# A change to a kernel

A Trainium2 kernel in Tile. Each change is traced through the code before it is run; then its result is given, and at the end why.

## The inputs

From the reference program:

~~~python
D_MODEL = 1024
BATCH = 1
SEQ = 256
DEPTH = 2
HEAD_DIM = 64
A_HEADS = 8
A_KV_HEADS = 2
A_GROUP = A_HEADS // A_KV_HEADS
A_WINDOW = 128
A_BLOCK = 128
A_BAND_BLOCKS = 3
B_HEADS = 8
GRID_W = 64
B_MAX_ROWS = 8
B_WIN_C = 16
B_QBLOCK_C = 16
B_KBAND_C = 32
FFN_HIDDEN = -(-8 * D_MODEL // (3 * 256)) * 256
ROPE_THETA = 10000.0
EPS = 1e-6
NEG = -1e30
A_Q_W = A_HEADS * HEAD_DIM
A_KV_W = A_KV_HEADS * HEAD_DIM
B_W = B_HEADS * HEAD_DIM
IN_WIDTHS = [A_Q_W, A_KV_W, A_KV_W, B_W, B_W, B_W, D_MODEL, D_MODEL]
IN_COLS = sum(IN_WIDTHS)
IN_SPLITS = np.cumsum(IN_WIDTHS)[:-1].tolist()
N_HEADS_A = 8
HEAD_DIM_A = 64
D_A = N_HEADS_A * HEAD_DIM_A
ATTN_PATTERNS = ((128, 1), (512, 4), (2048, 16))
ATTN_BLOCK = 128
NUM_BUCKETS = 32
MAX_DISTANCE = 2048
N_HEADS_M = 4
HEAD_DIM_M = 128
D_M = N_HEADS_M * HEAD_DIM_M
CONV_K = 4
MLSTM_CHUNK = 128
P_IN = 3 * D_A + 2 * D_M
D_FF = 2816
N_EXPERTS = 8
TOP_K = 2
D_FF_E = 3584
N_DENSE = (DEPTH + 1) // 2
N_MOE = DEPTH // 2
def setup_inputs(seed=0):
    out = dict(first_inputs(seed))
    for name, value in second_inputs(seed + 1).items():
        if name != "x":
            out[name + "_2"] = value
    return out
def setup_inputs(seed=0):
    import zlib
    import numpy as np
    out = dict(_drawn_inputs(seed))
    spreads = {}
    factors = {'attn_norm_g': 7.415,
     'q_norm_a': 8.0,
     'k_norm_a': 8.0,
     'sink_a': 8.0,
     'q_norm_b': 8.0,
     'k_norm_b': 8.0,
     'rel_bias_b': 2.836,
     'rel_bias_2': 3.507,
     'b_gate_2': 8.0,
     'conv_b_2': 8.0,
     'm_norm_g_2': 25.453,
     'router_b_2': 8.0}
    for name, (base, spread) in spreads.items():
        noise = np.random.default_rng([zlib.crc32(name.encode()), seed]).standard_normal(out[name].shape)
        drawn = base * np.exp(spread * noise) if base else spread * noise
        out[name] = __import__('jax').numpy.asarray(drawn.astype(out[name].dtype))
    for name, factor in factors.items():
        out[name] = (out[name] * factor).astype(out[name].dtype)
    return out
~~~

## The kernel

This version passes the check below. Parts that the changes do not touch are left out, as marked.

~~~python
import contextlib
import math
import numpy as np
import concourse.bass as bass
import concourse.tile as tile
from concourse import mybir
F32 = mybir.dt.float32
F32R = mybir.dt.float32r
I32 = mybir.dt.int32
BF16 = mybir.dt.bfloat16
AF = mybir.ActivationFunctionType
ALU = mybir.AluOpType
AX = mybir.AxisListType
S, D, NL, FF, FE, NE = 256, 1024, 2, 2816, 3584, 8
NEG = -1e30
ALPHA = (2.0 * NL) ** 0.25
TWO_PI = 2.0 * math.pi
# ... lines 18 to 24 left out
_SEG = [6, 4, 4]
_RANK = [0, 4, 1, 5, 2, 6, 3, 7]
_SMALL = 64
_ROOMS = [_SMALL if r > 3 else 128 for r in _RANK]
# ... lines 29 to 44 left out
def _constants():
# ... lines 46 to 49 left out
    key = np.arange(S)[None, :]
# ... lines 51 to 65 left out
    got = []
    for group, where in ((cols, False), (early, True)):
        at = 0
# ... lines 69 to 71 left out
        got.append(np.concatenate(list(group.values()), axis=1).astype(np.float32))
# ... lines 73 to 97 left out
class Weights:
# ... lines 99 to 101 left out
    def add(self, blocks, w, e, raw):
        name = "wpre" if e is None else "wexp"
        per, sub = 2048 // w, 1024 // w
        for i in range(0, len(blocks), per):
            part = blocks[i : i + per]
            n = len(part)
            key = (name, e)
# ... lines 109 to 113 left out
class Stream:
# ... lines 115 to 118 left out
        self.done, self.held, self.lead, self.free = -1, True, _AHEAD, set()
        self.slots, last, used = [], {}, {}
# ... lines 121 to 134 left out
    def room(self, a, n, w):
# ... lines 136 to 143 left out
        at = 2048 * int(a)
        return [k.wide[:, at : at + n * w].rearrange("p (n w) -> p n w", w=w)], n
    def load(self, upto):
        k = self.k
        while self.loaded < len(self.order.pieces) and (self.loaded < upto if upto else self.slots[self.loaded][1] <= self.done):
            if self.held and self.slots[self.loaded][0] == "xT":
                return
            name, e, at, n, w, _ = self.order.pieces[self.loaded]
# ... lines 152 to 198 left out
    def next(self):
        self.used += 1
        self.ahead(max(self.used, min(self.used + self.lead, self.over + _BUFS["wh"])))
        return self.ready.pop(self.used - 1)
    def release(self):
        p, _, _, plain = self.order.parts[self.over]
# ... lines 205 to 211 left out
        self.tiles = None
        self.gens, self.r, self.rh = {}, [None, None], [None, None]
# ... lines 214 to 219 left out
        self.gens[t, n] = None
        self.gens[t, n] = self.k.go(self.make(t, n, self))
# ... lines 222 to 230 left out
class Kernel:
    def __init__(self, tc, io, upto="all", orders=None):
        self.tc, self.nc, self.io = tc, tc.nc, io
# ... lines 234 to 250 left out
    def s2(self, *shape, dt=F32):
        return self.tl(self.work, "s2", [128, *shape], dt)
# ... lines 253 to 256 left out
    def ax(self, *shape):
        return self.tl(self.psum, "ax", [128, *shape])
    def mm(self, *shape):
        return self.tl(self.psum, "mm", [128, *shape])
    def c(self, name):
        a, b, early = _COLS[name]
        return self.early[:, a:b] if early else self.cst[:, a:b]
    def w(self, name, i=0):
        at, n = _ROOM[name]
# ... lines 266 to 268 left out
    def go(self, gen):
        self.side.append(gen)
        self.step(gen)
        return gen
# ... lines 273 to 283 left out
        for _ in range(_WAIT[name]):
            yield
    def until(self, *gens):
        while any(g in self.side for g in gens):
            yield
    def finish(self, *gens):
        for g in gens:
            while g in self.side:
                self.tick()
# ... lines 293 to 309 left out
    def project(self, lhs, nk, cols, done, k0=0, w=512, outer=0):
# ... lines 311 to 313 left out
        def part(t, j, blocks):
# ... lines 315 to 324 left out
        gen = self.parts(nk, w)
        for _ in range(inner):
# ... lines 327 to 330 left out
        rest = []
# ... lines 332 to 337 left out
    def project_T(self, xT, arr, l, c0, done):
# ... lines 339 to 343 left out
        for j, blocks in self.parts(8):
            for c in range(4):
                o = out[c // 2][:, c % 2]
                z = slice(128 * c, 128 * c + 128)
                for i, (wh, wl) in enumerate(blocks):
                    k = j + i
                    kw = dict(skip_group_check=True)
# ... lines 351 to 374 left out
        ps = self.ax(n, 128)
        for i in range(n):
            nc.tensor.transpose(ps[:, i], src(i), self.c("ident"))
# ... lines 378 to 385 left out
        ps = self.ax(n, 128)
        for i in range(n):
            nc.tensor.transpose(ps[:, i], src(i), self.c("ident"))
# ... lines 389 to 415 left out
    def normed(self, g, b, routed=False):
        st = [self.tiny(2, 6) for _ in range(2)]
        def f(t, n, xT):
# ... lines 419 to 426 left out
            mv = self.tiny(2)
            V.bn_aggr(mv, st[t])
            r = self.rstd(mv[:, 1:2], (1,), 1.0, 1e-5)
            Z = [slice(512 * i, 512 * i + 512) for i in range(2)]
# ... lines 431 to 443 left out
        while key not in d:
            yield
    def rope_tables(self):
        nc = self.nc
        pos = self.tiny(2)
        V = nc.gpsimd
# ... lines 450 to 457 left out
        V.tensor_scalar(n, n, MAGIC, None, op0=ALU.subtract)
        V.tensor_scalar(nh, n, 1.0 / 4096, MAGIC, op0=ALU.mult, op1=ALU.add)
        V.tensor_scalar(nh, nh, MAGIC, 4096.0, op0=ALU.subtract, op1=ALU.mult)
        V.tensor_tensor(nl, n, nh, op=ALU.subtract)
        rest, parts = TWO_PI, []
        for _ in range(4):
# ... lines 464 to 472 left out
        V.tensor_scalar(n, n, MAGIC, None, op0=ALU.subtract)
# ... lines 474 to 488 left out
        V = self.nc.vector
# ... lines 490 to 506 left out
        for _ in range(5):
# ... lines 508 to 511 left out
        V = self.nc.vector
# ... lines 513 to 521 left out
        V.tensor_tensor(out, qn, sw, op=ALU.add)
    def scores(self, t, h0, q, k, nk):
        ps = [self.ax(2, nk) for _ in range(2)]
# ... lines 525 to 531 left out
        V = nc.vector
        nt = nk // 128
        ps = self.scores(t, h0, q, k, nk)
# ... lines 535 to 565 left out
                nc.tensor.transpose(pt[:, i], p[:, i], self.c("ident"))
# ... lines 567 to 579 left out
    def attention(self, name, deps, q, k, v, bias, nk, sink, y, beside=None, turn=None):
# ... lines 581 to 585 left out
        live = []
        out, left = {}, {0: 2, 1: 2}
        while jobs or live:
            for item in list(live):
                t, gen = item
# ... lines 591 to 598 left out
            if jobs and self.quads < (_BESIDE if beside in self.side else _QUADS) and self.ticks - self.begun > _APART:
# ... lines 600 to 604 left out
                gen = self.softmax_quad(t, h0, q, k, v, bias, nk(t), sink, *out[t], beside)
# ... lines 606 to 610 left out
    def ffn(self, xT, gate_up, down, first, nxt):
# ... lines 612 to 617 left out
        for seg in (6, 5):
# ... lines 619 to 631 left out
            gens = {}
# ... lines 633 to 642 left out
            last = done + seg == nj
# ... lines 644 to 654 left out
    def branches(self, G, which, l):
        V = self.nc.vector
        for br, (wait, y, arr, side) in enumerate(which):
            def lhs(t, k):
                self.finish(wait)
# ... lines 660 to 683 left out
    def first_block(self, l, xT, nxt, heads):
        nc = self.nc
        V = nc.vector
        io = self.io
# ... lines 688 to 772 left out
        B = self.go(self.attention(
# ... lines 774 to 777 left out
            lambda t, h: bias[:, h, 128 - 128 * t : 384 - 128 * t], lambda t: S, None, yb, turn=turn,
# ... lines 779 to 786 left out
        self.bcast_row(g, io["ffn_g"][l])
# ... lines 788 to 795 left out
    def log_sigmoid(self, f, shape):
        nc = self.nc
        V = nc.vector
        e, z, q, p = [self.tiny(*shape) for _ in range(4)]
        V.tensor_scalar(e, f, -1.0, None, op0=ALU.mult)
        V.tensor_tensor(e, e, f, op=ALU.min)
        nc.scalar.activation(e, e, AF.Exp)
        yield
        V.tensor_scalar(z, e, 2.0, None, op0=ALU.add)
        V.reciprocal(z, z)
        V.tensor_tensor(z, z, e, op=ALU.mult)
        V.tensor_tensor(q, z, z, op=ALU.mult)
# ... lines 808 to 813 left out
        V.tensor_tensor(p, p, z, op=ALU.mult)
        V.tensor_scalar(e, f, 0.0, None, op0=ALU.min)
        V.tensor_tensor(e, e, p, op=ALU.subtract)
        yield
        return e
    def conv(self, ps, taps, h, xx, wait):
        nc = self.nc
        V = nc.vector
        d, th = self.s2(2, S), self.s2(S)
        xm, a = d[:, 0], d[:, 1]
        nc.scalar.copy(xm, ps)
        V.tensor_scalar(a, xm, taps[:, 3:4], taps[:, 4:5], op0=ALU.mult, op1=ALU.add)
        for j in range(1, 4):
            V.scalar_tensor_tensor(a[:, j:S], xm[:, 0 : S - j], taps[:, 3 - j : 4 - j], a[:, j:S], op0=ALU.mult, op1=ALU.add)
        nc.scalar.activation(th, a, AF.Tanh, scale=0.5)
        yield
        V.scalar_tensor_tensor(a, th, 1.0, a, op0=ALU.add, op1=ALU.mult)
        xx[h] = d
    def mlstm(self, l, deps, xx, thz, mg, bif, wif, out):
        nc = self.nc
        V, T = nc.vector, nc.tensor
        sc = 128.0 ** -0.5
        wm = []
        for i in range(3):
            w = self.s2(4, 128)
            nc.gpsimd.dma_start(w, self.io["w_m"][l, :, 4 * i : 4 * i + 4])
            wm.append(w)
        yield from self.until(*deps)
# ... lines 842 to 844 left out
        for h in range(4):
            ps = self.ax(2, S)
            T.matmul(ps[:, 0], wm[0][:, h], xcs[h], start=True, stop=True)
            T.matmul(ps[:, 1], wm[1][:, h], xcs[h], start=True, stop=True)
            d = self.s2(2, S)
# ... lines 850 to 852 left out
        for h0 in range(0, 4, 2):
            ps, d = self.ax(2, S), self.s2(2, S)
            for h in range(2):
                T.matmul(ps[:, h], wm[2][:, h0 + h], xms[h0 + h], start=True, stop=True)
            nc.scalar.copy(d, ps)
            vT += [d[:, 0], d[:, 1]]
            yield from self.wait("m2")
        pst, sums = self.ax(S), self.s2(S)
        for i in range(12):
            g = i % 4
            src = (qk[g][:, 0], qk[g][:, 1], vT[g])[i // 4]
            T.matmul(pst[32 * g : 32 * g + 32], wif[:, i], src, start=i < 4, stop=i >= 8, tile_position=(0, 32 * g))
        nc.scalar.copy(sums, pst)
        yield from self.wait("m16")
        psg = self.ax(2, 8)
        for t in range(2):
            T.matmul(psg[:, t], sums[:, 128 * t : 128 * t + 128], self.c("fold"), start=True, stop=True)
# ... lines 870 to 875 left out
        for t in range(2):
            ps = self.ax(4, 128)
            for h in range(4):
                T.transpose(ps[:, h], vT[h][:, 128 * t : 128 + 128 * t], self.c("ident"))
            d = vv[:, t]
            nc.gpsimd.memset(d[:, :, 128:129], 1.0)
            nc.scalar.copy(d[:, :, 0:128], ps)
            vx.append(d)
            yield from self.wait("m4")
        ps = self.ax(4, 128)
        for h in range(4):
            T.transpose(ps[:, h], qk[h][:, 1, 0:128], self.c("ident"))
        kt = self.s2(4, 128)
        nc.scalar.activation(kt, ps, AF.Copy, scale=sc)
        lf = yield from self.log_sigmoid(gf, (2, 4))
        yield from self.wait("m15")
        ps = self.ax(3, 4)
        for t in range(2):
            T.matmul(ps[:, t], self.c("upper"), lf[:, t], start=True, stop=True)
        T.matmul(ps[:, 2], self.c("ones"), lf[:, 0], start=True, stop=True)
        b, r, mp = self.tiny(3, 4), self.tiny(2, 4), self.tiny(2, 4)
        V.tensor_copy(b, ps)
        V.tensor_tensor(r, gi, b[:, 0:2], op=ALU.subtract)
# ... lines 899 to 901 left out
        for t in range(2):
            z = slice(128 * t, 128 * t + 128)
            mx = self.tiny(4)
            A, W = self.s2(4, 128), self.s2(4, 128)
            ps = self.ax(4, 128)
            for h in range(4):
                T.transpose(ps[:, h], r[:, t, h : h + 1].to_broadcast([128, 128]), self.c("ident"))
# ... lines 909 to 914 left out
            pss = self.ax(4, 128)
            for h in range(4):
                T.matmul(pss[:, h], qk[h][:, 1, z], qk[h][:, 0, z], start=True, stop=True)
            yield from self.wait("m7")
            for h in range(4):
                T.transpose(ps[:, h], mx[:, h : h + 1].to_broadcast([128, 128]), self.c("ident"))
            V.tensor_tensor(A, self.c("cmaskT")[:, None].to_broadcast([128, 4, 128]), ps, op=ALU.subtract)
# ... lines 922 to 928 left out
            if t:
                iw = self.tiny(4)
                V.tensor_tensor(iw, mp[:, 1], mx, op=ALU.subtract)
# ... lines 932 to 936 left out
            for h0 in range(0, 4, 2):
                ps = self.ax(2, 129)
                for h in range(2):
                    T.matmul(ps[:, h], W[:, h0 + h], vx[t][:, h0 + h], start=True, stop=True)
                nc.scalar.copy(num[:, h0 : h0 + 2], ps)
            yield from self.wait("m10")
            if t == 0:
# ... lines 944 to 946 left out
                for h0 in range(0, 4, 2):
                    ps = self.ax(2, 129)
                    for h in range(2):
                        T.matmul(ps[:, h], kt[:, h0 + h], vx[0][:, h0 + h], start=True, stop=True)
                    nc.scalar.copy(C[:, h0 : h0 + 2], ps)
            else:
                for h0 in range(0, 4, 2):
                    ps = self.ax(2, 129)
                    for h in range(2):
                        T.matmul(ps[:, h], qk[h0 + h][:, 0, z], C[:, h0 + h], start=True, stop=True)
# ... lines 957 to 959 left out
            ends.append(self.go(self.mlstm_out(t, num, em, thz[t], mg, out)))
        yield from self.until(*ends)
    def mlstm_out(self, t, num, em, thz, mg, out):
        nc = self.nc
        V = nc.vector
# ... lines 965 to 967 left out
        V.tensor_tensor(den, den, em, op=ALU.max)
        V.reciprocal(den, den)
        y = self.s2(4, 128)
        mv, st = self.tiny(4, 2), self.tl(self.small, "stats", [128, 4, 6])
        V.tensor_tensor(y, num[:, :, 0:128], den[:, :, None].to_broadcast([128, 4, 128]), op=ALU.mult)
        for h in range(4):
            V.bn_stats(st[:, h], y[:, h])
            V.bn_aggr(mv[:, h], st[:, h])
        rs = self.rstd(mv[:, :, 1], (4,), 1.0, 1e-5)
        yield from self.wait("m13")
        for h in range(4):
            V.tensor_scalar(y[:, h], y[:, h], mv[:, h, 0:1], rs[:, h : h + 1], op0=ALU.subtract, op1=ALU.mult)
        f = y.rearrange("p h d -> p (h d)")
        V.tensor_tensor(f, f, mg, op=ALU.mult)
        V.scalar_tensor_tensor(f, thz, 1.0, f, op0=ALU.add, op1=ALU.mult)
# ... lines 983 to 986 left out
    def ln_rows(self, l, i):
        g, b = self.row(D), self.row(D)
        self.bcast_row(g, self.io["ln_g"][l, i])
        self.bcast_row(b, self.io["ln_b"][l, i])
        return g, b
    def second_block(self, l, xT):
        nc, io = self.nc, self.io
        V = nc.vector
        x = self.x
        taps = self.tl(self.small, "taps", [128, 4, 5])
        nc.gpsimd.dma_start(taps, io["taps"][l])
        wif = self.s2(12, 32)
        nc.gpsimd.dma_start(wif, io["w_if"][l])
        bif = self.tl(self.small, "bif", [128, 8])
        self.bcast_row(bif, io["b_if"][l])
        mg = self.w("m_g")
        self.bcast_row(mg, io["m_g"][l])
        if l == 0:
            self.bias2 = self.w("bias").rearrange("p (a b) -> p a b", a=8)
            nc.gpsimd.dma_start(self.bias2, io["bias_d"])
            lc = self.s2(384)
            nc.gpsimd.dma_start(lc, io["lc"])
            nc.gpsimd.tensor_tensor(self.bias2, self.bias2, lc[:, None].to_broadcast([128, 8, 384]), op=ALU.add)
        bias = self.bias2
        G = [self.tl(self.keep, f"gate{t}", [128, 2 * D]) for t in range(2)]
        xx, thz, convs, gates = {}, {}, [], []
        def conv(c, ps):
            for i in range(2):
                convs.append(self.go(self.conv(ps[:, i], taps[:, c + i], c + i, xx, None)))
# ... lines 1016 to 1025 left out
        M = self.go(self.mlstm(l, convs, xx, thz, mg, bif, wif, ym))
        def keep(dst, scale):
            def f(c, ps):
                d = self.s2(2, S)
# ... lines 1030 to 1034 left out
        half = lambda h: slice(64 * (h % 2), 64 * (h % 2) + 64)
        pair = lambda h: (h // 4, h // 2 % 2)
        A = self.go(self.attention(
# ... lines 1038 to 1044 left out
        for n in range(2):
            bg = self.row(D)
            self.bcast_row(bg, io["b_gate"][l, n])
            for j in range(2):
                def gate(t, ps, g, b):
# ... lines 1050 to 1053 left out
                self.project(
                    xT, 8, [("w_gate_2", (l,), at, 512)],
                    lambda t, ps: gates.append(self.go(gate(t, ps, G[t][:, at : at + 512], bg[:, 512 * j : 512 * j + 512]))),
# ... lines 1057 to 1060 left out
        self.late = gates
        self.branches(G, ((A, ya, "w_br_a_2", 0), (M, ym, "w_br_m_2", 1)), l)
        g, b = self.ln_rows(l, 0)
# ... lines 1064 to 1069 left out
            self.project(self.mixed_lhs, 8, [("w_o_2", (l,), 512 * n, 512)], add, outer=4 if n else 0)
        if l % 2 == 0:
            g, b = self.ln_rows(l, 1)
            nxt = Transposed(self, self.normed(g, b))
            self.ffn(xT, (("ffn_w13_2", (l // 2,), 0), ("ffn_w13_2", (l // 2,), FF)), ("ffn_w2_2", (l // 2,)), ALPHA, nxt)
            return nxt
        if self.upto == "pre":
            xT.all()
            for t in range(2):
# ... lines 1079 to 1085 stand in the diff
        for t in range(2):
            mv.append(self.tiny(2))
            V.bn_aggr(mv[t], st[t])
            r.append(self.rstd(mv[t][:, 1:2], (1,), 1.0, 1e-5))
# ... lines 1090 to 1100 stand in the diff
        rw = self.s2(8, 8)
        nc.gpsimd.dma_start(rw, io["router_w"])
        rs = self.tl(self.small, "r_w", [128, 8, 16], F32R)
        nc.scalar.copy(rs[:, :, 0:8], rw)
        V.tensor_tensor(rs[:, :, 8:16], rw, rs[:, :, 0:8].bitcast(F32), op=ALU.subtract)
        rb = self.tl(self.small, "r_b", [16, 1])
        nc.gpsimd.dma_start(rb, io["router_b"])
        self.router = rs, rb
        self.counts = self.tl(self.small, "r_c", [128, 256], BF16)
        nc.gpsimd.tensor_copy(self.counts[:, 0:128], self.c("supper"))
        nc.gpsimd.tensor_copy(self.counts[:, 128:256], self.c("ones"))
    def routed(self, xT):
        nc = self.nc
        T = nc.tensor
        rs, rb = self.router
        ps = self.ax(2, 128)[0:16]
        for i, a in enumerate(xT.parts()):
            for k in range(8):
                T.matmul(ps.rearrange("p t c -> p (t c)"), rs[:, k], a[:, k], start=i == k == 0, stop=i == 1 and k == 7)
        both = self.s2(2, 128)[0:16]
        nc.vector.tensor_scalar(both, ps, rb, None, op0=ALU.add)
        self.logits = self.ax(2, 8)
        for t in range(2):
            T.matmul(self.logits[:, t], both[:, t], self.c("fold")[0:16], start=t == 0, stop=True, skip_group_check=True)
    def split_x(self, t):
# ... lines 1126 to 1129 left out
        nc.scalar.copy(self.xh[:, t], self.x[t])
        nc.vector.tensor_tensor(self.xl[:, t], self.x[t], self.xh[:, t].bitcast(F32), op=ALU.subtract)
    def route(self):
        nc = self.nc
        V, T = nc.vector, nc.tensor
        bc = [128, 2, 8]
        rev = self.c("rev8")[:, None].to_broadcast(bc)
        def top(L):
            v, at, oh = self.tiny(2), self.tiny(2), self.tiny(2, 8)
            V.reduce_max(v, L, axis=AX.X)
            V.tensor_tensor(oh, L, v[:, :, None].to_broadcast(bc), op=ALU.is_equal)
            V.tensor_tensor(oh, oh, rev, op=ALU.mult)
            V.reduce_max(at, oh, axis=AX.X)
            V.tensor_tensor(oh, oh, at[:, :, None].to_broadcast(bc), op=ALU.is_equal)
            return v, oh
        keep = lambda n, dt=F32: self.tl(self.small, n, [128, 2, 8], dt)
        gate, sel, key = keep("r_gate"), keep("r_sel", BF16), keep("r_key")
# ... lines 1147 to 1150 left out
        V.tensor_tensor(sel, o1, o2, op=ALU.add)
        ps = self.ax(3, 8)
        before, ones = self.counts[:, 0:128], self.counts[:, 128:256]
        T.matmul(ps[:, 0], before, sel[:, 0], start=True, stop=True)
        T.matmul(ps[:, 1], ones, sel[:, 0], start=True, stop=False)
        T.matmul(ps[:, 1], before, sel[:, 1], start=False, stop=True)
        V.scalar_tensor_tensor(key, ps[:, 0:2], 1.0, sel, op0=ALU.add, op1=ALU.mult)
        self.gate, self.key = gate, key
        self.most = self.tl(self.small, "r_most", [128, 1], I32)
        self.which = self.tl(self.small, "r_which", [128, 8], I32)
        self.rooms = self.tl(self.small, "r_rooms", [128, 8])
        self.gates, self.keys = keep("r_gates"), keep("r_keys")
        def rest():
            for _ in range(14):
                yield
            e, w = self.tiny(2), self.tiny(2)
            V.tensor_tensor(e, v2, v1, op=ALU.subtract)
# ... lines 1168 to 1173 left out
            V.tensor_tensor(gate, o1, o2, op=ALU.add)
            ps = self.ax(8)
            T.matmul(ps, ones, sel[:, 0], start=True, stop=False)
            T.matmul(ps, ones, sel[:, 1], start=False, stop=True)
            n, rank, over, most, at = self.tiny(8), self.tiny(8), self.tiny(8), self.tiny(1), self.tiny(8)
# ... lines 1179 to 1185 left out
            V.tensor_tensor(over, ps, self.rooms, op=ALU.subtract)
            V.reduce_max(most, over, axis=AX.X)
            V.tensor_scalar(most, most, 256.0, None, op0=ALU.add)
            V.tensor_copy(self.most, most)
# ... lines 1190 to 1195 left out
            V.tensor_copy(self.which, at)
            yield
            both = [128, 2, 8, 8]
            for src, dst in ((key, self.keys), (gate, self.gates)):
                got = self.s2(2, 8, 8)
                V.tensor_tensor(got, place[:, None].to_broadcast(both), src[:, :, None, :].to_broadcast(both), op=ALU.mult)
                V.reduce_sum(dst, got, axis=AX.X)
# ... lines 1203 to 1206 left out
        return rest()
    def place(self, i):
        if i not in self.places:
            self.places[i] = self.nc.values_load(
                self.which[0:1, i : i + 1], engines=(mybir.EngineType.SP,), min_val=0, max_val=NE - 1
            )
        return self.places[i]
    def gather(self, key, got, room=128):
        nc = self.nc
        V, T = nc.vector, nc.tensor
        oh = self.s2(4, 128, dt=F32R)
        for t in range(2):
            V.tensor_scalar(oh[:, t], self.c("iota" if room == 128 else "iota2"), key[:, t], None, op0=ALU.is_equal)
        yield from self.wait("g0")
        rows = []
        for n in range(2):
            ps = self.ax(512)
            z = slice(512 * n, 512 * n + 512)
            i = 0
            for t in range(2):
                for src in (self.xh, self.xl):
                    T.matmul(ps, oh[:, t], src[:, t, z], start=i == 0, stop=i == 3)
                    i += 1
            rows.append(self.s2(512))
            self.evac(rows[n], ps)
            yield
        if room == 128:
            while not self.free:
                yield
            both = self.tl(self.keep, "xTh", [128, 2, 8, 128], F32R)
        else:
            both = self.s2(1, 8, room)
        for n in range(2):
            yield from self.wait("g")
            z = slice(4 * n, 4 * n + 4)
            src = lambda i: rows[n][:, 128 * i : 128 * i + 128]
            if room == 128:
                self.split_T(src, 4, both[:, 0, z], both[:, 1, z])
            else:
                self.to_T(src, 4, both[:, 0, z])
        ps = self.ax(2, 128)
        for t in range(2):
# ... lines 1249 to 1255 stand in the diff
        self.finish(gen)
        oh, xT = (_Nothing(),) * 2 if self.dry else parts
        hT, gens = {}, {}
        many = room == 128
        if many:
            self.free = False
        def hidden_few(j, ps):
            us[j] = self.s2(512)
            nc.scalar.copy(us[j], ps)
# ... lines 1265 to 1267 left out
            got = []
            for i in (j - 1, j):
                ps, u = self.ax(4, 2, room), us.pop(i)
                for c in range(4):
                    T.transpose(ps[:, c].rearrange("p a b -> p (a b)"), u[:, 128 * c : 128 * c + 128], self.c("ident"))
                got.append(ps)
            for i, ps in zip((j - 1, j), got):
                w, d = self.s2(4, room), self.s2(2, 2, room)
                nc.scalar.copy(w, ps[:, :, 0])
# ... lines 1277 to 1282 left out
            nc.scalar.activation(u[:, 0], ps[:, 0:256], AF.Silu)
            V.tensor_tensor(u[:, 1], ps[:, 256:512], u[:, 0], op=ALU.mult)
            yield from self.wait("h")
            d = self.s2(2, 2, 128, dt=F32R)
            self.split_T(lambda i: u[:, 1, 128 * i : 128 * i + 128], 2, d[:, 0], d[:, 1])
            hT[j] = d
        def scatter(ps, rows):
            yh, yl = self.s2(512, dt=F32R), self.s2(512, dt=F32R)
# ... lines 1291 to 1339 stand in the diff
        for seg in _SEG:
            end = done + seg == FE // 256
            for j in range(done, done + seg):
                self.begin([(128 * k, [("exp_w13_2", (0,), 256 * j, 256), ("exp_w13_2", (0,), FE + 256 * j, 256)]) for k in range(8)], e=e, raw=not many)
                ps = self.mm(512)
                for k0, blocks in self.parts(8):
                    for i, b in enumerate(blocks):
                        k = k0 + i
                        if many:
                            self.mac(ps, (xT[:, 0, k], xT[:, 1, k]), b, k == 0, k == 7)
                        else:
                            z = 64 * (k % 2)
                            T.matmul(ps[z : z + 64], xT[:, 0, k], b, start=k < 2, stop=k > 5, tile_position=(0, z))
                    if k == 7:
                        gens[j] = self.go((hidden if many else hidden_few)(j, ps))
                    self.tick()
# ... lines 1356 to 1363 stand in the diff
            for k0, blocks in self.parts(4 * seg):
                for i, b in enumerate(blocks):
                    k, n = 2 * done + (k0 + i) // 2, (k0 + i) % 2
                    self.finish(gens[k // 2 if many else k // 2 | 1])
                    h = hT[k // 2]
                    if many:
                        self.mac(y[n], (h[:, 0, k % 2], h[:, 1, k % 2]), b, k == 0, k == nk - 1)
                    else:
# ... lines 1372 to 1380 stand in the diff
                self.tick()
                self.used()
            done += seg
            yield gens.get("y")
    def moe(self, xT, l):
        nc, tc = self.nc, self.tc
# ... lines 1387 to 1407 stand in the diff
        if not self.dry:
            self.stream.held, self.stream.lead = False, _BUFS["wh"]
            self.stream.load(0)
# ... lines 1411 to 1440 stand in the diff
                    spare = self.tiny(2, 8)
                    V.tensor_copy(spare, a)
                    V.tensor_copy(a[:, :, 0:7], spare[:, :, 1:8])
# ... lines 1444 to 1450 stand in the diff
        self.order = self.orders[1]
        self.stream = None if self.dry else Stream(self, self.order, e)
        yield
        self.order, self.stream = before
    def run(self):
        nc, tc, io = self.nc, self.tc, self.io
        with tc.tile_pool(name="keep", bufs=1) as self.keep, tc.tile_pool(name="ring", bufs=1) as self.ring, \
             tc.tile_pool(name="work", bufs=1) as self.work, tc.tile_pool(name="small", bufs=1) as self.small, \
             tc.tile_pool(name="psum", bufs=4, space=bass.MemoryType.PSUM) as self.psum, tc.manual_schedule():
            self.pos = self.tl(self.small, "posi", [128, 2], I32)
            nc.gpsimd.dma_start(self.pos, io["pos"])
# ... lines 1462 to 1466 left out
            x = io["x"]
            z = [slice(512 * n, 512 * n + 512) for n in range(2)]
            nc.sync.dma_start(self.x[0][:, z[0]], x[0:128, z[0]])
            nc.sync.dma_start(self.cst[:, 0:128], io["cst"][:, 0:128])
            self.between = lambda: self.bcast_row(g[:, z[0]], io["attn_g"][0, z[0]], nc.sync)
# ... lines 1472 to 1474 left out
            self.bcast_row(g[:, z[1]], io["attn_g"][0, z[1]], nc.sync)
# ... lines 1476 to 1478 left out
            nc.sync.dma_start(self.early, io["early"])
            nc.sync.dma_start(self.cst[:, 128:], io["cst"][:, 128:])
# ... lines 1481 to 1494 left out
            self.tables = self.go(self.rope_tables())
            for l in range(NL):
                if l + 1 < NL:
                    g = self.row(D)
                    self.bcast_row(g, io["attn_g"][l + 1])
# ... lines 1500 to 1504 left out
                if self.upto == f"a{l}":
                    xT.all()
                    for t in range(2):
                        nc.sync.dma_start(io["out"][128 * t : 128 * t + 128], self.x[t])
# ... lines 1509 to 1511 left out
            self.finish(*self.side)
def _bias_b(rb):
# ... lines 1514 to 1522 left out
    at = np.where(valid, dr * rb.shape[3] + np.clip(dc, 0, 30), n)
    flat = np.concatenate([rb.reshape(2, 8, n), np.full((2, 8, 1), NEG, np.float32)], axis=2)
    got = flat[:, :, at]
    return np.ascontiguousarray(got.transpose(0, 2, 1, 3, 4)).reshape(2, 128, 8 * 6 * 64)
# ... lines 1527 to 1533 left out
def _small(inp):
    a = {}
    a["x"] = inp["x"].reshape(S, D)
    a["pos"] = inp["positions"].reshape(2, 128).T
# ... lines 1538 to 1557 left out
def _pack(out, order, inp, name, e):
    for n, at_e, at, nb, w, part in order.pieces:
        if (n, at_e) != (name, e):
            continue
        rows = []
        for k0, cols in part:
            rows.append(np.concatenate([inp[r[0]][r[1]][k0 : k0 + 128, r[2] : r[2] + r[3]] for r in cols], axis=1))
        block = np.concatenate(rows, axis=1)
        out[at : at + block.size] = block.reshape(-1)
def build(inp, upto="all"):
# ... lines 1568 to 1570 left out
    io = {k: nc.dram_tensor(f"in_{k}", v.shape, mybir.dt.from_np(v.dtype), kind="ExternalInput").ap() for k, v in arrays.items()}
    sizes = {"wpre": (sum(int(np.prod(inp[k].shape)) for k in _PRE),), "wexp": (NE, 3 * D * FE)}
    for k, shape in sizes.items():
        io[k] = nc.dram_tensor(f"in_{k}", shape, F32, kind="ExternalInput").ap()
    io["out"] = nc.dram_tensor("out_0_dram", (S, D), F32, kind="ExternalOutput").ap()
    dry = Kernel(_Nothing(), {k: _Nothing() for k in io}, upto)
    dry.run()
    with tile.TileContext(nc) as tc:
        Kernel(tc, io, upto, dry.orders).run()
# ... lines 1580 to 1582 left out
    for e in range(NE):
        _pack(arrays["wexp"][e], dry.orders[0], {n: inp[n][:, e] for n in ("exp_w13_2", "exp_w2_2")}, "wexp", 0)
    return nc, {f"in_{k}": v for k, v in arrays.items()}
def kernel(**inputs):
# ... lines 1587 to 1589 left out
    return r.results[0]["out_0_dram"].reshape(1, S, D)
~~~

## The check

Each version is built for the chip and then run in the instruction-level simulator with its race detector on. The run must end, and the outputs must be finite and agree with the reference within bounds. A version can fail by a data race, a semaphore race, a deadlock, NaN or inf, wrong values, a read of memory that it has not written, or a refusal by the build. The simulator fills memory that was never written with NaN and refuses most reads of bytes that still belong to an earlier tile. Tile gives a tile its slot at its first write; tiles of one tag take their slots in the order in which the code first writes them, while other ready work may be reordered; a deadlock over slots is found when the kernel is built.

## Change 1, to the kernel above

~~~diff
--- before.py
+++ after.py
@@ -1079,7 +1079,7 @@
                 nc.sync.dma_start(io["out"][128 * t : 128 * t + 128], x[t])
             return
         self.moe(xT, l)
-    def last_norm(self, st, g, b, out):
+    def last_norm(self, st, g, b):
         nc = self.nc
         V = nc.vector
         mv, r = [], []
@@ -1090,11 +1090,11 @@
         Z = [slice(512 * n, 512 * n + 512) for n in range(2)]
         for t in range(2):
             x = self.x[t]
-            for z, y in zip(Z, out[t]):
-                V.scalar_tensor_tensor(y, x[:, z], mv[t][:, 0:1], g[:, z], op0=ALU.subtract, op1=ALU.mult)
-            for z, y in zip(Z, out[t]):
-                V.scalar_tensor_tensor(y, y, r[t], b[:, z], op0=ALU.mult, op1=ALU.add)
-                nc.sync.dma_start(self.io["out"][128 * t : 128 * t + 128, z], y)
+            for z in Z:
+                V.scalar_tensor_tensor(x[:, z], x[:, z], mv[t][:, 0:1], g[:, z], op0=ALU.subtract, op1=ALU.mult)
+            for z in Z:
+                V.scalar_tensor_tensor(x[:, z], x[:, z], r[t], b[:, z], op0=ALU.mult, op1=ALU.add)
+                nc.sync.dma_start(self.io["out"][128 * t : 128 * t + 128, z], x[:, z])
     def load_router(self):
         nc, io = self.nc, self.io
         V = nc.vector
@@ -1249,7 +1249,7 @@
             T.transpose(ps[:, t], oh[:, t].bitcast(F32), self.c("ident"))
         nc.scalar.copy(oh[:, 2:4], ps)
         got += [oh, both]
-    def expert(self, e, got, gate, added, room=128, final=False):
+    def expert(self, e, got, gate, added, room=128):
         nc = self.nc
         V, T = nc.vector, nc.tensor
         gen, parts = got
@@ -1291,49 +1291,19 @@
             nc.scalar.copy(yh, ps)
             V.tensor_tensor(yl, ps, yh.bitcast(F32), op=ALU.subtract)
             yield from self.wait("y")
+            while self.few:
+                yield
             for t in range(2):
-                for n, z in rows:
-                    ps = self.ax(512)
-                    kw = {} if many else dict(tile_position=(z.start, 0))
-                    T.matmul(ps, oh[z, 2 + t], yh[z], start=True, stop=False, **kw)
-                    T.matmul(ps, oh[z, 2 + t], yl[z], start=False, stop=True, **kw)
+                out = [self.ax(512) for _ in rows]
+                for i, part in enumerate((yh, yl)):
+                    for ps, (n, z) in zip(out, rows):
+                        kw = {} if many else dict(tile_position=(z.start, 0))
+                        T.matmul(ps, oh[z, 2 + t], part[z], start=i == 0, stop=i == 1, **kw)
+                for ps, (n, z) in zip(out, rows):
                     xs = self.x[t][:, 512 * n : 512 * n + 512]
                     V.scalar_tensor_tensor(xs, ps, gate[:, t], xs, op0=ALU.mult, op1=ALU.add)
+                    added(t, n)
                     yield
-        total = {}
-        def weighted():
-            og = self.s2(4, 128)
-            for t in range(2):
-                V.tensor_scalar(og[:, t], oh[:, t].bitcast(F32), gate[:, t], None, op0=ALU.mult)
-            yield
-            yield
-            ps = self.ax(2, 128)
-            for t in range(2):
-                T.transpose(ps[:, t], og[:, t], self.c("ident"))
-            nc.scalar.copy(og[:, 2:4], ps)
-            yield
-            for t in range(2):
-                for n in range(2):
-                    total[t, n] = self.mm(512)
-                    T.matmul(total[t, n], self.c("ident"), self.x[t][:, 512 * n : 512 * n + 512], start=True, stop=False, skip_group_check=True)
-                yield
-            total["og"] = og
-        def scatter_last(ps):
-            ys = self.s2(512)
-            nc.scalar.copy(ys, ps)
-            self.finish(total["gen"])
-            for t in range(2):
-                for n in range(2):
-                    z = slice(64 * n, 64 * n + 64)
-                    T.matmul(
-                        total[t, n], total["og"][z, 2 + t], ys[z], start=False, stop=True, tile_position=(64 * n, 0), skip_group_check=True
-                    )
-            for t in range(2):
-                for n in range(2):
-                    nc.scalar.copy(self.x[t][:, 512 * n : 512 * n + 512], total[t, n])
-                    added(t, n, total[t, n])
-            return
-            yield
         nk = FE // 128
         y, us = None, {}
         done = 0
@@ -1356,8 +1326,6 @@
                     self.used()
             if many:
                 self.free = end
-            if final and end:
-                total["gen"] = self.go(weighted())
             if y is None:
                 y = [self.mm(512) for _ in range(2)] if many else self.ax(512)
             self.begin([(128 * k, [("exp_w2_2", (0,), 512 * n, 512)]) for k in range(2 * done, 2 * (done + seg)) for n in range(2)], e=e, raw=not many)
@@ -1372,9 +1340,7 @@
                         z = 64 * n
                         T.matmul(y[z : z + 64], h[:, k % 2], b, start=k == 0, stop=k == nk - 1, tile_position=(0, z))
                 if k == nk - 1 and n:
-                    if final:
-                        gens["y"] = [self.go(scatter_last(y))]
-                    elif many:
+                    if many:
                         gens["y"] = [self.go(scatter(y[i], [(i, slice(0, 128))])) for i in range(2)]
                     else:
                         gens["y"] = [self.go(scatter(y, [(i, slice(64 * i, 64 * i + 64)) for i in range(2)]))]
@@ -1387,21 +1353,18 @@
         V = nc.vector
         xT.all()
         rest = self.route()
-        rows = self.ln_rows(l, 1)
         col = lambda a, e: a[:, :, e : e + 1]
         got = {}
-        def gather(*which):
-            for e in which:
-                if e:
-                    yield from self.until(rest)
-                yield from self.gather(col(self.keys if e else self.key, e), got[e][1], _ROOMS[e])
-        def gathers(*which):
-            which = [e for e in which if e < NE]
-            gen = gather(*which)
-            for e in which:
+        def gather(e):
+            if e:
+                yield from self.until(rest)
+            yield from self.gather(col(self.keys if e else self.key, e), got[e][1], _ROOMS[e])
+        def gathers(e):
+            if e < NE:
+                gen = gather(e)
                 got[e] = gen, []
-            self.go(gen)
-        self.free = True
+                self.go(gen)
+        self.free, self.few = True, False
         gathers(0)
         self.go(rest)
         gathers(1)
@@ -1411,30 +1374,36 @@
             self.stream.ahead(self.stream.used + self.stream.lead)
             self.stream.lead = _LEAD
         st = [self.tl(self.small, f"r_st{t}", [128, 2, 6]) for t in range(2)]
-        last = []
         for e in range(0, NE, 2):
             end = e + 2 == NE
-            added = lambda t, n, x: V.bn_stats(st[t][:, n], x)
-            first = self.expert(e, got[e], col(self.gates if e else self.gate, e), None, _ROOMS[e])
-            second = self.expert(e + 1, got[e + 1], col(self.gates, e + 1), added, _ROOMS[e + 1], end)
+            def added(t, n):
+                if end:
+                    V.bn_stats(st[t][:, n], self.x[t][:, 512 * n : 512 * n + 512])
+            first = self.expert(e, got[e], col(self.gates if e else self.gate, e), lambda t, n: None, _ROOMS[e])
+            second = None
             for i in range(len(_SEG)):
-                last = next(first)
+                self.few = False
+                if e and i == 0:
+                    gathers(e + 1)
                 if i + 1 == len(_SEG):
-                    gathers(e + 2, e + 3)
-                    if end:
-                        over = nc.values_load(self.most[0:1, 0:1], min_val=0, max_val=2 * S)
+                    gathers(e + 2)
+                if end and i == 0:
+                    rows = self.ln_rows(l, 1)
+                next(first)
+                if i + 1 == len(_SEG) and end:
+                    over = nc.values_load(self.most[0:1, 0:1], min_val=0, max_val=2 * S)
+                second = second or self.expert(e + 1, got[e + 1], col(self.gates, e + 1), added, _ROOMS[e + 1])
+                self.few = not (end and i + 1 == len(_SEG))
                 next(second)
-            self.finish(*last)
+        self.few = False
         self.finish(*self.side)
-        out = [[self.s2(512) for _ in range(2)] for _ in range(2)]
-        self.last_norm(st, *rows, out)
         with tc.If(over > 256):
             V.tensor_tensor(self.key, self.key, self.rooms[:, None, :].to_broadcast([128, 2, 8]), op=ALU.subtract)
             with tc.For_i(0, NE) as e, self.again(e):
                 got = []
-                self.free = True
+                self.free, self.few = True, False
                 gen = self.go(self.gather(col(self.key, 0), got))
-                for last in self.expert(-1, (gen, got), col(self.gate, 0), None):
+                for last in self.expert(-1, (gen, got), col(self.gate, 0), lambda t, n: None):
                     pass
                 self.finish(*last)
                 for a in (self.key, self.gate):
@@ -1444,7 +1413,7 @@
             for t in range(2):
                 for n in range(2):
                     V.bn_stats(st[t][:, n], self.x[t][:, 512 * n : 512 * n + 512])
-            self.last_norm(st, *rows, [[self.x[t][:, 512 * n : 512 * n + 512] for n in range(2)] for t in range(2)])
+        self.last_norm(st, *rows)
     @contextlib.contextmanager
     def again(self, e):
         before = self.order, self.stream
~~~

### Trace

1. Hunks in order.
- `last_norm` loses `out` and now writes `x[:, z]` in place.
- `expert` loses `final`.
- `scatter` gains a `while self.few` hold, takes one `ax` tile per row up front, and calls `added(t, n)`.
- `weighted` and `scatter_last` go, with their four `mm` tiles.
- `moe` moves `ln_rows` to pair 6, i = 0. Gathers become single generators. `added` becomes a closure over `end`.
- `self.finish(*last)` goes from the main loop, and the `last_norm` calls merge into one after the `If`.

2. `last_norm`. For t = 0, both halves get `(x - mean) * g`, then both get `* r + b`, then one DMA leaves each half. Could normalising half 0 spoil the statistics? `mv` and `r` for both t come from `st` in the first loop, before any write to `x`, and no later line re-reads raw `x`. Each elementwise op has identical input and output patterns, so there is no partial overlap. All operands are in SBUF, and the scalars `mv[t][:, 0:1]` and `r[t]` are [128,1] fp32. The DMA waits for its VectorE writer through Tile's dependency on x.

3. Position of `last_norm`. It sits at the level of `with tc.If`, so it runs on both paths. Not taken: `st` comes from `added`. Taken: `st` is rewritten from `x` inside the If. Previously `out` was stored once before the If and again inside it; now there is one store after it, covering rows 0-255 and both halves.

4. Banks in `scatter`, `many` case. `rows` has one entry, so `out` is one `ax` tile. The matmuls are yh with start=True and stop=False, then yl with start=False and stop=True. This is the same chain as before.

5. Banks in `scatter`, few case. `rows` is (0, 0:64), (1, 64:128). The issue order is out[0] from yh rows 0-63, out[1] from yh rows 64-127, then yl to each. The PSUM page of the Trainium skill says two row tiles writing one bank × quadrant collide. Do the two share a bank? Each tile is 512 fp32, 2 KiB, a full bank, and two live tiles never share a bank. Each `start=True` therefore clears only its own tile's bits, and the interleaved groups do not disturb each other. `tile_position=(z.start, 0)` matches the start partitions of the operands, and the output starts at partition 0.

6. Slots of `ax`. The pool has `bufs=4`, with tags ax and mm filling eight banks. Longest-lived is the few expert's `y = self.ax(512)`. `hidden_few` takes two tiles and evacuates them in the following loop. At the few scatter, `y` is read by yh and yl before `self.wait("y")`, so it is free by the time `out` takes two. When the many scatters run beside few hidden work (pair 6, i = 2), the count is y 1, hidden 2, scatter 1: four. Each many scatter reads its one tile before yielding, so the two many scatters do not hold tiles across a yield together. No circular wait appears.

7. Can `while self.few` spin for ever? Trace pair 0:
- i = 0: few = False, next(first), few = True, next(second). No scatter exists yet.
- i = 1: the same.
- i = 2: next(first) launches two many scatters while few is False, few becomes True, and next(second) runs. That call finishes only `gens[...]` of hidden work, and its gather `gen` was finished at i = 0; neither tests `few`. The few scatter is then launched.
- Pair 2, i = 0: few = False, and next(first) ticks through 48 hidden steps, so held scatters proceed.
- Pair 6, i = 2: few is set to `not (True and True)` = False, so nothing is held there.
`self.few = False` also precedes `self.finish(*self.side)`. The loop path sets `self.free, self.few = True, False` before its expert. No `finish` waits on a scatter while few is True.

8. Extra s2 lifetime. Unfinished scatters keep yh and yl: four tiles from the many pair, two from the few one, plus each `oh`. Meanwhile the second's last segment allocates us, w and d. The s2 count is in unprinted lines, so the total cannot be formed. The removed code also drops `og`, `ys` and the four `out` tiles. The printed lines show no cycle; this remains the unresolved residue.

9. Generators and keys. got[1] is launched before the loop; got[2] at pair 0, i = 2; got[3] at pair 2, i = 0, before `second or self.expert(...)`. That expression is evaluated after next(first), so `got[e + 1]` exists. For e = 6, gathers(8) is rejected by `e < NE`. A generator is truthy, so `second` is created once.

10. `self.free` and `xTh`. gather(2) is launched at i = 2 with free False and spins. Expert 0 sets `self.free = end`, True after its last hidden segment, so the new `xTh` is written after all reads of the old one have been issued. Expert 2 runs `self.finish(gen)` before `self.free = False`. gather(3) has room 64 and takes `self.s2(1, 8, room)`, never testing `free`. No hang.

11. `added` and its late binding. Expert 5's scatter is still unfinished across the pair boundary. When it runs, the shared cell `end` is already True, so it calls `bn_stats` on `st` before experts 6 and 7 have contributed. Does this stale statistic survive? Expert 7's scatter writes the same `st[t][:, n]` for every t and n later, replacing all six values. Expert 6's callback is `lambda t, n: None`.

12. Is expert 6's contribution in `x` when expert 7 takes statistics? Expert 6's scatters enter `side` at the end of next(first) with few True from i = 1? Correction: i = 2 sets few False at its head and it stays False. They need `wait("y")` and two more steps, while next(second) has four hidden segments of ticks before expert 7's scatter is even launched. The body of `tick` is not printed; `finish` relies on it advancing side work. Expert 7's `bn_stats` follows its own update of that half, and Tile orders the read after the writes. Expert 5's updates complete during pair 6.

13. `rows` and `over`. `ln_rows(l, 1)` runs at pair 6, i = 0, once, before the only reader. Its row slots come from tiles whose readers are long past. `self.most` is written in `rest`, which gather(1) awaits, so the load after next(first) reads written data. Removing `finish(*last)` is covered by `finish(*self.side)` before the If. Orders of `begin` are still first then second per i, and the dry and real runs share them, so the packed weights match.

14. Weighing. No certain fault was found. The riskiest new access is the paired row-tile matmuls, closed by `out = [self.ax(512) for _ in rows]`, a full bank each. The early `bn_stats` is closed by expert 7's overwrite. Left over is a possible slot deadlock in s2 from the longer-held yh/yl, which the printed lines do not support. The version is expected to pass.

Verdict before the run: it passes the check (chance of passing: 86 in 100).

### Result

The version passed the check.

## Why change 1 passed

A near version deadlocked:

~~~text
DeadlockException: Deadlock detected!
Tile s2_3705_17628 (needed by I-17616, BassTileLoopBlock from kernel.py::1433) is waiting for a slot of tag 's2' of pool 'work' (bufs=24); only 4 of that tag's slots are held (by s2_3697_17588, s2_3698_17589, s2_3699_17590, s2_3700_17591), but this control-flow block can't start until as many are free as its body uses.
If the tiles on a line above must be live at the same time, raise bufs= for their tag or give some of them another tag.
  line 1591, in kernel: nc, arrays = build({k: np.asarray(v) for k, v in inputs.items()})
  line 1581, in build: with tile.TileContext(nc) as tc:
~~~

From that version to this one (the hunks that bear on the fault; 6 others are left out):

~~~diff
--- before.py
+++ after.py
@@ -1091,9 +1091,9 @@
         for t in range(2):
             x = self.x[t]
-            for z, y in zip(Z, out[t]):
-                V.scalar_tensor_tensor(y, x[:, z], mv[t][:, 0:1], g[:, z], op0=ALU.subtract, op1=ALU.mult)
-            for z, y in zip(Z, out[t]):
-                V.scalar_tensor_tensor(y, y, r[t], b[:, z], op0=ALU.mult, op1=ALU.add)
-                nc.sync.dma_start(self.io["out"][128 * t : 128 * t + 128, z], y)
+            for z in Z:
+                V.scalar_tensor_tensor(x[:, z], x[:, z], mv[t][:, 0:1], g[:, z], op0=ALU.subtract, op1=ALU.mult)
+            for z in Z:
+                V.scalar_tensor_tensor(x[:, z], x[:, z], r[t], b[:, z], op0=ALU.mult, op1=ALU.add)
+                nc.sync.dma_start(self.io["out"][128 * t : 128 * t + 128, z], x[:, z])
     def load_router(self):
         nc, io = self.nc, self.io
@@ -1412,28 +1375,34 @@
             self.stream.lead = _LEAD
         st = [self.tl(self.small, f"r_st{t}", [128, 2, 6]) for t in range(2)]
-        last = []
         for e in range(0, NE, 2):
             end = e + 2 == NE
-            added = lambda t, n, x: V.bn_stats(st[t][:, n], x)
-            first = self.expert(e, got[e], col(self.gates if e else self.gate, e), None, _ROOMS[e])
-            second = self.expert(e + 1, got[e + 1], col(self.gates, e + 1), added, _ROOMS[e + 1], end)
+            def added(t, n):
+                if end:
+                    V.bn_stats(st[t][:, n], self.x[t][:, 512 * n : 512 * n + 512])
+            first = self.expert(e, got[e], col(self.gates if e else self.gate, e), lambda t, n: None, _ROOMS[e])
+            second = None
             for i in range(len(_SEG)):
-                last = next(first)
+                self.few = False
+                if e and i == 0:
+                    gathers(e + 1)
                 if i + 1 == len(_SEG):
-                    gathers(e + 2, e + 3)
-                    if end:
-                        over = nc.values_load(self.most[0:1, 0:1], min_val=0, max_val=2 * S)
+                    gathers(e + 2)
+                if end and i == 0:
+                    rows = self.ln_rows(l, 1)
+                next(first)
+                if i + 1 == len(_SEG) and end:
+                    over = nc.values_load(self.most[0:1, 0:1], min_val=0, max_val=2 * S)
+                second = second or self.expert(e + 1, got[e + 1], col(self.gates, e + 1), added, _ROOMS[e + 1])
+                self.few = not (end and i + 1 == len(_SEG))
                 next(second)
-            self.finish(*last)
+        self.few = False
         self.finish(*self.side)
-        out = [[self.s2(512) for _ in range(2)] for _ in range(2)]
-        self.last_norm(st, *rows, out)
         with tc.If(over > 256):
             V.tensor_tensor(self.key, self.key, self.rooms[:, None, :].to_broadcast([128, 2, 8]), op=ALU.subtract)
             with tc.For_i(0, NE) as e, self.again(e):
                 got = []
-                self.free = True
+                self.free, self.few = True, False
                 gen = self.go(self.gather(col(self.key, 0), got))
-                for last in self.expert(-1, (gen, got), col(self.gate, 0), None):
+                for last in self.expert(-1, (gen, got), col(self.gate, 0), lambda t, n: None):
                     pass
                 self.finish(*last)
@@ -1445,8 +1414,5 @@
                 for n in range(2):
                     V.bn_stats(st[t][:, n], self.x[t][:, 512 * n : 512 * n + 512])
-            for t in range(2):
-                for n in range(2):
-                    V.tensor_copy(out[t][n][:, 0:1], self.x[t][:, 0:1])
-            self.last_norm(st, *rows, [[self.x[t][:, 512 * n : 512 * n + 512] for n in range(2)] for t in range(2)])
+        self.last_norm(st, *rows)
     @contextlib.contextmanager
     def again(self, e):
~~~

The near version broke at the fallback. The `tc.For_i(0, NE)` body is a gather and a whole expert, and the message states the rule: a control-flow block cannot start until as many slots are free "as its body uses". Of 24 `s2` slots only 4 were held, so the body must use more than 20.

The near version wrote `out = [[self.s2(512) for _ in range(2)] for _ in range(2)]` before the `If`. It touched the tiles again after the loop, with `V.tensor_copy(out[t][n][:, 0:1], self.x[t][:, 0:1])`. All four had to live across the loop that was waiting for their slots. The names `s2_3697_17588` to `s2_3700_17591` are four consecutive tiles, likely these. The message does not name `out`.

The starting kernel had the same four tiles but no such copy. Their last reader was the output DMA before the `If`, so they could be released.

This version writes `V.scalar_tensor_tensor(x[:, z], x[:, z], r[t], b[:, z], ...)` in place and calls `self.last_norm(st, *rows)` once after the `If`, so no `out` tile exists. `self.finish(*self.side)` issues every held scatter before the block, so no generator carries `yh`, `yl` or `oh` into it.

On a chip. No chip run of this version is shown, and a pass in the simulator leaves that open.

The trace in hindsight. The forecast was right. Steps 2 and 3 rightly cleared the in-place norm and its single call on both paths, and step 14 rested the forecast on the full banks and expert 7's overwrite, but the near fault was only brushed. Step 8 lists "the four `out` tiles" as space saved and looks for slot trouble in the held scatters, never at the block's demand for more than 20 free slots.

Step 7, "ticks through 48 hidden steps", is unfounded: 6 × 8 = 48 counts k blocks, while `self.tick()` runs once per item of `self.parts(8)`, whose body is left out.

Step 12 rests on unseen `tick` and `_WAIT`, and step 13's "readers are long past" on unseen `row` allocation.

The pass settles the `s2` doubt of step 8 for the build, and the statistics order of steps 11 and 12 only if the checked run skipped the fallback, which rewrites `st`.

To carry over. When a change keeps tiles for use after a Tile loop or `If`, count the slots they hold against what the block's body uses of that tag, and find each tile's last access relative to the block.
